# A change to a kernel

A Trainium2 kernel in raw Bass. Each change is traced through the code before it is run; then its result is given, and at the end why.

## The inputs

From the reference program:

~~~python
D_MODEL = 1024
BATCH = 1
SEQ = 2048
DEPTH = 2
N_MIXERS = 2
N_A_LAYERS = (DEPTH + 1) // 2
N_B_LAYERS = DEPTH // 2
BLOCK_Q = 128
RMS_EPS = 1e-6
N_BUCKETS = 32
MAX_DISTANCE = 128
N_BIAS_COLS = 16
A_HEADS = 16
A_HEAD_DIM = D_MODEL // A_HEADS
A_WIDTH = A_HEADS * A_HEAD_DIM
A_Q_RANK = D_MODEL // 4
A_KV_RANK = D_MODEL // 8
IDX_HEADS = 8
IDX_DIM = 64
TOPK_MAX = 256
A_IN = A_Q_RANK + A_KV_RANK + IDX_DIM + IDX_HEADS + A_WIDTH
B_HEADS = 8
B_HEAD_DIM = D_MODEL // (2 * B_HEADS)
B_WIDTH = B_HEADS * 2 * B_HEAD_DIM
B_IN = 4 * B_WIDTH
kernel_name = "hybrid_dsa_diffattn_adaln_block"
_drawn_inputs = setup_inputs
def setup_inputs(seed: int = 0) -> dict:
    key = jax.random.key(seed)
    ks = iter(jax.random.split(key, 32))
    def nrm(shape, fan_in, scale=1.0):
        return jax.random.normal(next(ks), shape, jnp.float32) * (scale * fan_in ** -0.5)
    def gain(shape):
        return 1.0 + 0.05 * jax.random.normal(next(ks), shape, jnp.float32)
    na, nbl = N_A_LAYERS, N_B_LAYERS
    return {
        "x": jax.random.normal(next(ks), (BATCH, SEQ, D_MODEL), jnp.float32),
        "c": jax.random.normal(next(ks), (BATCH, D_MODEL), jnp.float32),
        "rel_bias": 0.5 * jax.random.normal(next(ks), (N_BUCKETS, N_BIAS_COLS), jnp.float32),
        "mod_w": nrm((DEPTH, D_MODEL, 3 * D_MODEL), D_MODEL, 0.5),
        "mod_b": 0.02 * jax.random.normal(next(ks), (DEPTH, 3 * D_MODEL), jnp.float32),
        "pre_g": gain((DEPTH, D_MODEL)),
        "post_g": gain((DEPTH, D_MODEL)),
        "a_w_in": nrm((na, D_MODEL, A_IN), D_MODEL),
        "a_q_norm": gain((na, A_Q_RANK)),
        "a_kv_norm": gain((na, A_KV_RANK)),
        "a_kidx_norm": gain((na, IDX_DIM)),
        "a_w_uq": nrm((na, A_Q_RANK, A_WIDTH), A_Q_RANK),
        "a_w_qidx": nrm((na, A_Q_RANK, IDX_HEADS * IDX_DIM), A_Q_RANK),
        "a_w_uk": nrm((na, A_HEADS, A_KV_RANK, A_HEAD_DIM), A_KV_RANK),
        "a_w_uv": nrm((na, A_HEADS, A_KV_RANK, A_HEAD_DIM), A_KV_RANK),
        "a_w_out": nrm((na, A_WIDTH, D_MODEL), A_WIDTH),
        "b_w_in": nrm((nbl, D_MODEL, B_IN), D_MODEL),
        "b_lam_q1": 0.1 * jax.random.normal(next(ks), (nbl, B_HEAD_DIM), jnp.float32),
        "b_lam_k1": 0.1 * jax.random.normal(next(ks), (nbl, B_HEAD_DIM), jnp.float32),
        "b_lam_q2": 0.1 * jax.random.normal(next(ks), (nbl, B_HEAD_DIM), jnp.float32),
        "b_lam_k2": 0.1 * jax.random.normal(next(ks), (nbl, B_HEAD_DIM), jnp.float32),
        "b_subln": gain((nbl, 2 * B_HEAD_DIM)),
        "b_w_out": nrm((nbl, B_WIDTH, D_MODEL), B_WIDTH),
    }
def setup_inputs(seed=0):
    import zlib
    import numpy as np
    out = dict(_drawn_inputs(seed))
    spreads = {}
    factors = {'a_q_norm': 2.947,
     'a_kv_norm': 2.897,
     'a_kidx_norm': 2.892,
     'b_lam_q1': 5.671,
     'b_lam_k1': 8.0,
     'b_lam_q2': 8.0,
     'b_lam_k2': 8.0,
     'b_subln': 3.864}
    for name, (base, spread) in spreads.items():
        noise = np.random.default_rng([zlib.crc32(name.encode()), seed]).standard_normal(out[name].shape)
        drawn = base * np.exp(spread * noise) if base else spread * noise
        out[name] = __import__('jax').numpy.asarray(drawn.astype(out[name].dtype))
    for name, factor in factors.items():
        out[name] = (out[name] * factor).astype(out[name].dtype)
    return out
~~~

## The kernel

This version passes the check below. Parts that the changes do not touch are left out, as marked.

~~~python
import math
from contextlib import ExitStack
import concourse.bass as bass
import numpy as np
from concourse import mybir
F32 = mybir.dt.float32
F32R = mybir.dt.float32r
BF16 = mybir.dt.bfloat16
U16 = mybir.dt.uint16
I32 = mybir.dt.int32
ALU = mybir.AluOpType
ACT = mybir.ActivationFunctionType
AX = mybir.AxisListType
ds = bass.ds
P = 128
T = 2048
D = 1024
KD = D // P
NB = T // P
# ... lines 20 to 22 left out
NBUCKETS, MAXDIST, NMAPS = 32, 128, 16
NEG = -1.0e30
LOWEST = -3.0e38
QR, KVR, ID, IH = D // 4, D // 8, 64, 8
SMALL = QR + KVR + ID + IH
TOPK = 256
HD = 64
LAMBDA_INIT = 0.8 - 0.6 * math.exp(-0.3)
# ... lines 31 to 51 left out
class Stage:
    def __init__(self, nc, sems, name):
        self.nc, self.sems, self.name, self.ctx, self.own = nc, sems, name, ExitStack(), []
# ... lines 55 to 58 left out
    def sb(self, name, shape, dt):
        return self.ctx.enter_context(self.nc.sbuf_tensor(f"{self.name}_sb_{name}", shape, dt))
    def ps(self, name, shape, dt=F32):
        return self.ctx.enter_context(self.nc.psum_tensor(f"{self.name}_ps_{name}", shape, dt))
    def sem(self, name):
        self.own.append(self.sems.new(f"{self.name}_sem_{name}"))
        return self.own[-1]
# ... lines 66 to 120 left out
        block = st.block()
        ALL_SMALL = 16 * 8
        @block.sync
        def _(sp):
            sp.dma_start(c[:], ins["c"].rearrange("b (k p) -> p (b k)", p=P), allow_slow_non_contiguous=True).then_inc(c_in, 16)
            modulation.load(sp, w, w_in, w_used, ins["mod_w"], EARLY[:2])
            sp.dma_start(modulation.bcol[:], ins["mod_b"].rearrange("l (k p) -> p l k", p=P), allow_slow_non_contiguous=True).then_inc(small_in, 16)
            sp.dma_start(modulation.preg[:], ins["pre_g"].rearrange("l (k p) -> p l k", p=P), allow_slow_non_contiguous=True).then_inc(small_in, 16)
            sp.dma_start(relb[:], ins["rel_bias"]).then_inc(small_in, 16)
            sp.dma_start(onehot[:], ins["onehot"]).then_inc(small_in, 16)
            for j, name in enumerate(("b_lam_q1", "b_lam_k1", "b_lam_q2", "b_lam_k2")):
                sp.dma_start(lams[:, j], ins[name][0].partition_broadcast(P)).then_inc(small_in, 16)
            for n in (2, 3):
                l, third, half = chunk_place(EARLY[n])
                sp.wait_ge(w_used, n - 1)
                c0 = third * D + half * 512
                sp.dma_start(w[:, n % 2], ins["mod_w"][l].rearrange("(k p) n -> p k n", p=P)[:, :, c0:c0 + 512]).then_inc(w_in[n % 2], 16)
            sp.wait_ge(bias_done, 1)
            sp.dma_start(bias_dram, bvec[:].unsqueeze(1).to_broadcast([NMAPS, P, 384])).then_inc(stored, 16)
            sp.wait_ge(stored, 16)
        @block.scalar
        def _(act):
            act.wait_ge(c_in, 16)
            nc.scalar.activation(cact[:], c[:], ACT.Silu).then_inc(c_ready, 1)
            act.wait_ge(lam_dot, 2)
            nc.scalar.activation(lexp[:], ldot[:], ACT.Exp).then_inc(lam_exp, 1)
        @block.tensor
        def _(pe):
            pe.wait_ge(c_ready, 1)
            modulation.multiply(nc, pe, w, w_in, w_used, EARLY, pcol, None)
            pe.wait_ge(small_in, ALL_SMALL)
            nc.tensor.matmul(pbias[0:NMAPS, 0:384], relb[:], onehot[:], start=True, stop=True).then_inc(bias_mm, 1)
# ... lines 153 to 172 left out
def stage_input(nc, sems, name, x_dram, ada, layer, ident, hT):
    hT_hi, hT_lo = hT
    with Stage(nc, sems, name) as st:
# ... lines 176 to 183 left out
        eps_set, squared, rooted, inverted, normed, turned, scaled, split_hi, split_lo = (
            st.sem(n) for n in ("eps_set", "squared", "rooted", "inverted", "normed", "turned", "scaled", "split_hi", "split_lo"))
        idle_sp = st.sem("idle_sp")
        block = st.block()
# ... lines 188 to 194 left out
        def _(pool):
            st.start_at_one(pool)
            nc.gpsimd.memset(eps[:], EPS).then_inc(eps_set, 1)
        @block.sync
        def _(sp):
            def load(g, u):
                sp.dma_start(x[:, u], x_dram[ds(g * 512, 512), :].rearrange("(j p) n -> p j n", p=P)).then_inc(x_in[u], 16)
            def step(g, u, last):
                if not isinstance(g, int) or g + 2 < G:
                    sp.wait_ge(normed, g * 4 + 5)
                    sp.sem_inc(idle_sp, 1)
                    load(g + 2, u)
            for j in range(4):
                sp.dma_start(x[:, 0, j], x_dram[j * P:(j + 1) * P, :]).then_inc(x_in[0], 16)
            load(1, 1)
            groups(sp, step)
# ... lines 211 to 237 left out
        def _(pe):
            def step(g, u, last):
                for k in range(KD):
                    pe.wait_ge(normed, g * 4 + 5)
                    pe.wait_ge(scaled, g * KD + 1)
                    for j in range(4):
                        m = nc.tensor.transpose(pt[:, k, j * P:(j + 1) * P], xn[:, j, k * P:(k + 1) * P], ident[:])
                    m.then_inc(turned, 1)
            groups(pe, step)
        @block.vector
        def _(dve):
            def step(g, u, last):
                dve.wait_ge(rooted, g + 2)
                dve.wait_ge(normed, g * 4 + 1)
                nc.vector.reciprocal(rs[:], sd[:]).then_inc(inverted, 1)
                dve.wait_ge(inverted, g + 2)
                dve.wait_ge(turned, g * KD + 1)
                for j in range(4):
                    nc.vector.tensor_scalar(xn[:, j], x[:, u, j], rs[:, j:j + 1], None, ALU.mult).then_inc(normed, 1)
                for k in range(KD):
                    dve.wait_ge(scaled, g * KD + k + 2)
                    nc.vector.tensor_copy(hT_hi[:, k, ds(g * 512, 512)], h[:, k % 2]).then_inc(split_hi, 1)
                    dve.wait_ge(split_hi, g * KD + k + 2)
                    nc.vector.tensor_tensor(hT_lo[:, k, ds(g * 512, 512)], h[:, k % 2], hT_hi[:, k, ds(g * 512, 512)],
                                            ALU.subtract).then_inc(split_lo, 1)
            groups(dve, step)
class Job:
    def __init__(self, kind, xT, KB, weights, units, scale, hi_dram, lo_dram=None):
        self.kind, self.xT, self.KB, self.weights, self.pairs, self.scale = kind, xT, KB, weights, units // 2, scale
        self.hi_dram, self.lo_dram, self.split = hi_dram, lo_dram, kind == "split"
def stage_project(nc, sems, name, jobs):
    KBMAX = max(job.KB for job in jobs)
    with Stage(nc, sems, name) as st:
        VKB = max(job.KB for job in jobs if job.kind == "values") if any(job.kind == "values" for job in jobs) else 0
        w = st.sb("w", [P, 2, KBMAX, P], F32)
        w_hi, w_lo = (st.sb(n, [P, 2, KBMAX, P], F32R) for n in ("w_hi", "w_lo"))
# ... lines 274 to 276 left out
        w_hi_done, w_lo_done, summed, left_hi, left = (st.sem(n) for n in ("w_hi_done", "w_lo_done", "summed", "left_hi", "left"))
# ... lines 278 to 284 left out
        block = st.block()
# ... lines 286 to 295 left out
        def _(sp):
            def load(job, i, u):
                sp.dma_start(w[:, u, 0:job.KB], job.weights(i * 2 + u)).then_inc(w_in[u], 16)
            def store(job, i, u, n):
                for g in range(G):
                    sp.wait_ge(left, n * 4 + (1 + CREDIT + g + 1))
                    sp.sem_inc(idle_sp, 1)
                    for dram, buf in ([(job.hi_dram, o_hi), (job.lo_dram, o_lo)] if job.split else [(job.hi_dram, o_lo)]):
                        if job.kind == "values":
                            t0 = u * (T // 2) + g * 2 * P
                            dst = dram[t0:t0 + 2 * P, ds(i * (2 * P), 2 * P)].rearrange("(j p) e -> p j e", p=P)
                            src = buf[:, g].rearrange("p (j e) -> p j e", j=2)
                        else:
                            dst, src = dram[ds((i * 2 + u) * P, P), g * 512:(g + 1) * 512], buf[:, g]
# ... lines 310 to 328 left out
        def _(pool):
# ... lines 330 to 332 left out
            def split_weights(job, i, n0):
                for u in range(2):
                    n = n0 + u
                    pool.wait_ge(w_in[u], (i + (base[jobs.index(job)] // 2 + 1)) * 16 + 1)
                    if job.kind == "values":
                        hi, lo = (values_weights(x, job, i)[:, :, u * P:(u + 1) * P] for x in (v_hi, v_lo))
                        pool.wait_ge(summed, n0 * 4 + 1)
                    else:
                        hi, lo = (x[:, u, 0:job.KB] for x in (w_hi, w_lo))
# ... lines 342 to 348 left out
        def _(pe):
            def unit(c, job, i, u, n):
                xT_hi, xT_lo = job.xT
                KB = job.KB
# ... lines 353 to 374 left out
        def _(act):
            def unit(c, job, i, u, n):
                each = 32 if job.split else 16
                for g in range(G):
                    act.wait_ge(stored[g], (i * 2 + u) * each + (1 + store_base[c]))
                    act.wait_ge(summed, n * 4 + (1 + CREDIT + g + 1))
                    if job.split:
                        nc.scalar.activation(o_hi[:, g].bitcast(F32R), acc[:, u, g], ACT.Copy, scale=job.scale).then_inc(left_hi, 1)
                    else:
                        nc.scalar.activation(o_lo[:, g], acc[:, u, g], ACT.Silu if job.kind == "silu" else ACT.Copy, scale=job.scale).then_inc(left_hi, 1)
            units(act, unit)
        @block.vector
        def _(dve):
            def unit(c, job, i, u, n):
                for g in range(G):
                    if g == 0 and not job.split:
                        dve.wait_ge(left, n * 4 + (1 + CREDIT))
                    dve.wait_ge(left_hi, n * 4 + (g + 2))
                    if job.split:
                        nc.vector.scalar_tensor_tensor(o_lo[:, g], acc[:, u, g], job.scale, o_hi[:, g], ALU.mult, ALU.subtract).then_inc(left, 1)
                    else:
                        dve.sem_inc(left, 1)
            units(dve, unit)
def stage_narrow(nc, sems, ins, hT, ident, widx, cqT, ckvT, kidxT):
    hT_hi, hT_lo = hT
    with Stage(nc, sems, "narrow") as st:
        w = st.sb("w", [P, 2, SMALL], F32)
        w_hi, w_lo = (st.sb(n, [P, KD, SMALL], F32R) for n in ("w_hi", "w_lo"))
# ... lines 403 to 411 left out
        gains_in, consts, w_hi_done, w_lo_done, summed, squared, rooted, inverted, normed, turned, left_hi, left_lo, chain = (
# ... lines 413 to 415 left out
        block = st.block()
# ... lines 417 to 439 left out
        def _(pool):
            for j, (a, b) in enumerate(segs):
                nc.gpsimd.memset(inv_n[:, j:j + 1], 1.0 / (b - a)).then_inc(consts, 1)
            for k in range(KD):
                pool.wait_ge(w_in[k % 2], 16 * (k // 2 + 1))
                nc.gpsimd.tensor_copy(w_hi[:, k], w[:, k % 2]).then_inc(w_hi_done, 1)
                pool.wait_ge(w_hi_done, k + 1)
                nc.gpsimd.tensor_tensor(w_lo[:, k], w[:, k % 2], w_hi[:, k], ALU.subtract).then_inc(w_lo_done, 1)
# ... lines 448 to 497 left out
        def _(dve):
# ... lines 499 to 506 left out
            for tb in range(NB):
# ... lines 508 to 516 left out
                if tb >= 2:
                    dve.wait_ge(turned, tb - 1)
                for j, (a, b) in enumerate(segs):
                    nc.vector.tensor_scalar(norm[:, tb % 2, a:b], acc[:, tb % 2, a:b], rs[:, j:j + 1], None, ALU.mult).then_inc(normed, 1)
                nc.vector.tensor_scalar(widx[:, tb], acc[:, tb % 2, SMALL - IH:SMALL], IH ** -0.5 * ID ** -0.5, None,
                                        ALU.mult).then_inc(normed, 1)
# ... lines 523 to 544 left out
PV_BEFORE = [sum(NPVQ[:r]) for r in range(len(PAIRS) + 1)]
READERS = [[place for place, r in enumerate(PAIRS) if NPVQ[place] > c] for c in range(G)]
def pieces(b, i):
# ... lines 548 to 554 stand in the diff
    NCHUNK = M * BEFORE[NB]
    NQUAD = BEFORE[NB]
    NPV = PV_BEFORE[-1]
# ... lines 558 to 560 left out
    NSPLIT = M * sum(SPLIT)
# ... lines 562 to 565 left out
    with Stage(nc, sems, name) as st:
# ... lines 567 to 570 left out
        near, near_next = (st.sb(n, [P, M, NEAR], F32) for n in ("near", "near_next"))
        near_mask = st.sb("near_mask", [P, NM, NEAR], F32) if V2 else None
        lg = st.sb("lg", [P, LR, T], F32)
        lg2 = st.sb("lg2", [P, LR2, T], F32) if M == 2 else None
# ... lines 575 to 577 left out
        mx = st.sb("mx", [P, NB, M, 8], F32)
        negm = st.sb("negm", [P, NB, M], F32)
        rec, ratio = (st.sb(n, [P, NB], F32) if M == 2 else None for n in ("rec", "ratio"))
        s_ps, t_ps, o_ps = st.ps("s", [P, SR, 512]), st.ps("t", [P, TR, 4, P]), st.ps("o", [P, OR, 512])
        k_in, near_in, near_done, s_done, s_left, dve_chain, max_done, exp_done, mixed, mix_chain, turned, t_left, pv_quad, half_done, o_left, masked, mx_set = (
            st.sem(n) for n in ("k_in", "near_in", "near_done", "s_done", "s_left", "dve_chain", "max_done", "exp_done", "mixed", "mix_chain",
# ... lines 584 to 589 stand in the diff
            r, late = divmod(p - LAG - 2, 2)
            if not 0 <= r < NPAIR:
                return []
# ... lines 593 to 595 left out
        def walk(engine, place):
            for p in range(TAIL):
                place(0, p, None)
            with engine.Fori(0, heads - 1) as h:
# ... lines 600 to 603 left out
            for p in range(TAIL, NB):
                place(heads - 1, p, None)
# ... lines 606 to 610 left out
        def _(sp):
            def load_q(h, r):
                cols = slice(PAIRS[r] * PAIR, (PAIRS[r] + 1) * PAIR)
                if V2:
                    rows = ds(h * HD, HD)
                    sp.dma_start(q[:, r % QS, 0].bitcast(F32), q_dram[0:2, rows, cols]).then_inc(q_in[r % QS], 16)
                    for part in range(2):
                        sp.dma_start(q[(1 - part) * HD:(2 - part) * HD, r % QS, 1].bitcast(F32), q_dram[part, rows, cols]).then_inc(q_in[r % QS], 16)
                else:
                    sp.dma_start(q[:, r % QS], q_dram[0, ds(h * P, P), cols]).then_inc(q_in[r % QS], 16)
            def load_k(h, piece):
                keys = slice(piece * (T // KPIECES), (piece + 1) * (T // KPIECES))
                dst = k[:, ds(h % 2, 1), keys].rearrange("p o t -> p (o t)")
# ... lines 624 to 630 left out
            def load_v(h, c):
                dst = v[:, ds(h % 2, 1), 4 * c:4 * c + 4].rearrange("p o j e -> p (o j) e")
                sp.dma_start(dst, v_dram[c * 512:(c + 1) * 512].rearrange("(j p) e -> p j e", p=P)[:, :, ds(h * width, width)]).then_inc(v_in[c], 16)
            def store(h, r):
# ... lines 635 to 637 left out
                sp.dma_start(o_dram[ds(h * width, width), cols], o_sb[0:width, r % OS]).then_inc(o_stored[r % OS], 16)
            def step(h, r, before, following):
                if h is not None:
                    sp.wait_ge(s_done, h * NCHUNK + M * BEFORE[2 * r + 2])
# ... lines 642 to 648 left out
                if r == 0 and h is not None:
                    sp.wait_ge(near_done, h + 1)
                    sp.sem_inc(idle_sp, 1)
                    load_near(h if following is None else following)
                for head, n in ((before, r + NPAIR), (h, r)):
                    if head is not None and 0 <= n - 3 < NPAIR:
                        store(head, n - 3)
                if r >= KPIECES and h is not None and following is not None:
# ... lines 657 to 664 left out
                load_q(0, r)
            for c in range(4):
# ... lines 667 to 672 stand in the diff
                for r in range(3):
                    step(h + 1, r, h, h + 2)
            for r in range(3, NPAIR):
                step(heads - 2, r, None, heads - 1)
            for r in range(3):
                step(heads - 1, r, heads - 2, None)
            for r in range(3, NPAIR):
                step(heads - 1, r, None, None)
            for r in range(3):
                step(None, r, heads - 1, None)
            for u in range(OS):
                sp.wait_ge(o_stored[u], 1 + heads * NPAIR // OS * 16)
            sp.wait_ge(near_in, (heads + 1) * 16 * M)
        if V2:
            @block.gpsimd
            def _(pool):
                with pool.Fori(0, heads) as h:
                    pool.wait_ge(near_done, h + 1)
                    for p in range(NB):
                        if with_mask(p):
                            n, b = NMASKED[p], ORDER[p]
                            used = [x for x in range(p) if with_mask(x) and NMASKED[x] == n - NM]
                            if used:
                                pool.wait_ge(s_left, SR + h * NCHUNK + BEFORE[used[0] + 1])
# ... lines 697 to 702 stand in the diff
            pe.sem_inc(t_left, TR)
            pe.sem_inc(o_left, OR)
            if V2:
                pe.wait_ge(mx_set, 2)
            def logits(h, p, i, slot):
# ... lines 708 to 713 left out
                pe.wait_ge(s_left, h * NCHUNK + n + M)
# ... lines 715 to 783 left out
        def _(dve):
# ... lines 785 to 789 left out
            def logits(h, p, i, m):
                b, n, c0 = ORDER[p], chunk_no(p, i, m), i * 512
                dst, slot, top = (lg, p % LR, mx[:, p, m]) if m == 0 else (lg2, p % LR2, mx[:, p, m])
# ... lines 793 to 902 left out
KEYS = mask_offset(NB)
# ... lines 904 to 914 left out
        block = st.block()
        @block.sync
        def _(sp):
            for part in range(2):
                rows = slice(part * ID, (part + 1) * ID)
                sp.dma_start(k_hh[rows].bitcast(F32), kidxT[0]).then_inc(k_in, 16)
                sp.dma_start(k_ll[rows].bitcast(F32), kidxT[1]).then_inc(k_in, 16)
            for i, b in enumerate(SELECTING):
                if i >= 4:
                    sp.wait_ge(scored, 2 * IH * (i // 2 - 1))
                for part in range(2):
                    sp.dma_start(q[part * ID:(part + 1) * ID, i % 4].bitcast(F32),
                                 qidx[part].rearrange("(h d) t -> d h t", d=ID)[:, :, b * P:(b + 1) * P]).then_inc(q_in[i % 4], 16)
        @block.gpsimd
        def _(pool):
            nc.gpsimd.memset(causal[:], 0.0).then_inc(causal_step, 1)
            pool.wait_ge(causal_step, 1)
            nc.gpsimd.affine_select(out=causal[:], in_=causal[:], compare_op=ALU.is_ge, fill=LOWEST, base=0,
                                    pattern=[[-1, P]], channel_multiplier=1).then_inc(causal_step, 1)
        @block.tensor
        def _(pe):
            pe.wait_ge(k_in, 64)
            for n, (i, b, h) in enumerate(units):
                if h == 0:
                    pe.wait_ge(q_in[i % 4], 32 * (i // 4 + 1))
                if n >= 2:
                    pe.wait_ge(relued, n - 1)
                for a, z in chunks(b):
                    out = s_ps[:, n % 2, a:z]
                    nc.tensor.matmul(out, q[:, i % 4, h], k_hh[:, a:z], start=True, stop=False)
                    x = nc.tensor.matmul(out, q[:, i % 4, h], k_ll[:, a:z], start=False, stop=True)
                x.then_inc(scored, 1)
        @block.scalar
        def _(act):
            for n, (i, b, h) in enumerate(units):
                act.wait_ge(scored, n + 1)
                if n >= 2:
                    act.wait_ge(summed, n - 1)
                nc.scalar.activation(relu[:, n % 2, 0:(b + 1) * P], s_ps[:, n % 2, 0:(b + 1) * P], ACT.Relu).then_inc(relued, 1)
# ... lines 954 to 984 left out
def stage_select(nc, sems, ins, scores, junk, threshold, modulation, ada, gp_dram, cqT, ckvT, qT, kT, v):
# ... lines 986 to 995 left out
    with Stage(nc, sems, "select") as st:
        cq_hi, cq_lo = (st.sb(n, [P, 2, T], F32R) for n in ("cq_hi", "cq_lo"))
        ckv_hi, ckv_lo = (st.sb(n, [P, T], F32R) for n in ("ckv_hi", "ckv_lo"))
        w, w_hi, w_lo = (st.sb(n, [P, 2, 2 * P], t) for n, t in (("w", F32), ("w_hi", F32R), ("w_lo", F32R)))
# ... lines 1000 to 1004 left out
        cq_in, ckv_in, w_hi_done, w_lo_done, multiplied, left, hi_done, lo_done, counted_dve, counted_act, chain, tried, mod_used, gate_in, gate_added, gate_done, gate_stored, columns_done = (
# ... lines 1006 to 1008 left out
        block = st.block()
# ... lines 1010 to 1012 left out
        def _(sp):
# ... lines 1014 to 1033 left out
            for t, (x, kind, n, g) in enumerate(TILES):
# ... lines 1035 to 1040 left out
                if kind == "v":
                    sp.wait_ge(left, t + 1)
                    dst = v[g * 2 * P:(g + 1) * 2 * P, n * 2 * P:(n + 1) * 2 * P].rearrange("(j p) e -> p j e", p=P)
                    sp.dma_start(dst, o_plain[:, t % RO].rearrange("p (j e) -> p j e", j=2)).then_inc(stored[t % RO], 16)
                else:
                    sp.wait_ge(lo_done, t + 1)
                    for part, buf in ((0, o_hi), (1, o_lo)):
                        dst = (qT if kind == "q" else kT)[part]
# ... lines 1049 to 1080 left out
        def _(pe):
            def tile(t, x, kind, n, g):
# ... lines 1083 to 1097 left out
                else:
                    cols = slice(g * 512, (g + 1) * 512)
                    for k in range(2 if kind == "q" else 1):
                        hi, lo = (cq_hi[:, k, cols], cq_lo[:, k, cols]) if kind == "q" else (ckv_hi[:, cols], ckv_lo[:, cols])
# ... lines 1102 to 1189 left out
def stage_mask(nc, sems, scores, threshold, mask):
    bits = threshold.bits
    U16_HALVES = lambda t: t[:].bitcast(U16).rearrange("p (n two) -> p n two", two=2)
    with Stage(nc, sems, "mask") as st:
# ... lines 1194 to 1204 left out
        block = st.block()
        @block.scalar
        def _(act):
            def mask_out(n):
                o, N = COLS[PLACES[n]]
                act.wait_ge(kept_done, n + 1)
                nc.scalar.activation(mask[:, o:o + N], kept[:, n % 2, 0:N], ACT.Copy, scale=-NEG, bias=NEG).then_inc(masked, 1)
            for n, i in enumerate(PLACES):
                o, N = COLS[i]
                act.wait_ge(settled, 1 if n < ND else 2)
                if n >= 2:
                    act.wait_ge(summed, n - 1)
                nc.scalar.activation(counted[:, n % 2, 0:N], scores[:, o:o + N], ACT.Sign, bias=minus[:, n:n + 1].bitcast(F32),
                                     accum_out=signs[:, n:n + 1]).then_inc(summed, 1)
                if n >= 2:
                    mask_out(n - 2)
            mask_out(NS - 2)
            mask_out(NS - 1)
        @block.gpsimd
        def _(pool):
            for n, i in enumerate(PLACES):
                nc.gpsimd.memset(size[:, n:n + 1], float(COLS[i][1])).then_inc(sizes, 1)
        @block.vector
        def _(dve):
# ... lines 1229 to 1259 left out
            def take(n):
# ... lines 1261 to 1266 left out
                nc.vector.scalar_tensor_tensor(need[:, n:n + 1], rank[:, h, N - 1:N], 0.5, size[:, n:n + 1], ALU.mult, ALU.add).then_inc(need_step, 1)
                dve.wait_ge(need_step, 2 * n + 1)
                nc.vector.scalar_tensor_tensor(need[:, n:n + 1], signs[:, n:n + 1], -0.5, need[:, n:n + 1], ALU.mult, ALU.add).then_inc(need_step, 1)
                dve.wait_ge(need_step, 2 * n + 2)
                nc.vector.scalar_tensor_tensor(taken[:, h, 0:N], rank[:, h, 0:N], need[:, n:n + 1], equal[:, h, 0:N], ALU.is_le, ALU.mult).then_inc(taken_done, 1)
# ... lines 1272 to 1284 left out
            step(nc.vector.tensor_scalar(size[:], size[:], -0.5, float(TOPK), ALU.mult, ALU.add))
            next_values()
            compare(0)
            for n in range(NS):
                take(n)
# ... lines 1290 to 1300 stand in the diff
        o, gate, scaled = (st.sb(n, [P, NU, 2, GT], F32) for n in ("o", "gate", "scaled"))
        gated = st.sb("gated", [P, 2, 2, GT], F32)
        og_hi, og_lo = (st.sb(n, [P, 2, KD, GT], F32R) for n in ("og_hi", "og_lo"))
        x = st.sb("x", [P, 2, 2, D], F32)
        z, out = (st.sb(n, [P, 2, D], F32) for n in ("z", "out"))
        ysq = st.sb("ysq", [P, D], BF16)
        eps = st.sb("eps", [P, 1], F32)
        ss, sd, rs = (st.sb(n, [P, 2], F32) for n in ("ss", "sd", "rs"))
        if M == 2:
            ones, gcol = st.sb("ones", [P, 1], F32), st.sb("gcol", [P, 1], F32)
            hsq = st.sb("hsq", [P, NU, 2, GT], F32)
# ... lines 1312 to 1320 stand in the diff
        block = st.block()
        def groups(engine, step):
            with engine.Fori(0, NG // 2 - 1) as i:
# ... lines 1324 to 1327 left out
        def after(engine, sem, count):
            if not (isinstance(count, int) and count <= 0):
                engine.wait_ge(sem, count + 1)
        @block.sync
        def _(sp):
            def load(g, par, first):
                for u in range(NU):
# ... lines 1335 to 1337 left out
                    for dram, buf in ((o_dram, o), (gate_dram, gate)):
# ... lines 1339 to 1342 left out
                sp.dma_start(x[:, par], x_dram[ds(g * GT, GT), :].rearrange("(j p) n -> p j n", p=P)).then_inc(x_in[par], 16)
            def step(g, par, last):
                if not isinstance(g, int):
                    load(g + 2, par, False)
                for j in range(2):
# ... lines 1348 to 1360 stand in the diff
            groups(sp, step)
            for j in range(2):
                after(sp, stored[j], NG * 16)
        @block.gpsimd
        def _(pool):
            st.start_at_one(pool)
            nc.gpsimd.memset(eps[:], EPS).then_inc(consts_set, 1)
            if M == 2:
                nc.gpsimd.memset(ones[:], 1.0 / P).then_inc(consts_set, 1)
            def step(g, par, last):
                for j in range(2):
                    if j == 0:
                        pool.wait_ge(x_in[par], 1 + (g + 2 - par) * 8)
                    after(pool, z_done, g * 2 + j + 1)
                    after(pool, stored[j], g * 16)
                    nc.gpsimd.tensor_tensor(out[:, j], z[:, j], x[:, par, j], ALU.add).then_inc(added, 1)
            groups(pool, step)
        @block.tensor
        def _(pe):
            def turn(g, u):
# ... lines 1381 to 1383 left out
                for kk in range(2):
                    for j in range(2):
                        m = nc.tensor.transpose(inv_ps[:, u % 2, kk, j * P:(j + 1) * P], inv_wide[:, j, (2 * u + kk) * P:(2 * u + kk + 1) * P], ident[:])
                m.then_inc(turned, 1)
            def head_sums(g):
                if M == 2:
                    after(pe, h_squared, g * NU + NU)
                    after(pe, h_meaned, g)
                    for k in range(heads):
                        for j in range(2):
                            m = nc.tensor.matmul(head_ps[:, j, k:k + 1], hsq[:, k // 2, k % 2, j * P:(j + 1) * P], ones[:], start=True, stop=True)
                    m.then_inc(h_summed, 1)
            def project(g, par, j, n):
                if n == 0:
                    after(pe, z_done, (g - 1) * 2 + j + 1)
                terms = [(a, b, k) for k in range(KD) for a, b in ((og_hi, w_hi), (og_lo, w_hi), (og_hi, w_lo))]
                for i, (a, b, k) in enumerate(terms):
# ... lines 1401 to 1407 stand in the diff
                    m.then_inc(y_done, 1)
            def step(g, par, last):
                project(g, par, 0, 0)
# ... lines 1411 to 1415 left out
                    turn(g + 1, 1)
                project(g, par, 1, 0)
                if not last:
# ... lines 1419 to 1425 stand in the diff
            groups(pe, step)
        @block.scalar
        def _(act):
            def square_heads(g):
                if M == 2:
                    for u in range(NU):
                        after(act, o_in[u], (g + 1) * 32)
                        after(act, h_summed, g)
                        nc.scalar.activation(hsq[:, u], o[:, u], ACT.Square).then_inc(h_squared, 1)
                    after(act, h_meaned, g + 1)
                    after(act, inverted, g)
# ... lines 1437 to 1442 left out
            def norm(g, j):
# ... lines 1444 to 1448 left out
                nc.scalar.activation(sd[:, j:j + 1], ss[:, j:j + 1], ACT.Sqrt, bias=eps[:], scale=1.0 / D).then_inc(y_rooted, 1)
            def prepare(g, par, norm_between=None):
                square_heads(g)
                for u in range(NU):
                    split_hi(g, par, u)
                    if u == 1 and norm_between is not None:
                        norm(norm_between, 0)
            def step(g, par, last):
                if last:
                    norm(g, 0)
# ... lines 1459 to 1465 stand in the diff
            prepare(0, 0)
            groups(act, step)
        @block.vector
        def _(dve):
            def widen(g):
                l1 = sums.rearrange("p b (h m) -> p b h m", m=M)[:, ds(g * 2, 2), :, 0]
                after(dve, widened, g)
                if M == 2:
                    after(dve, h_meaned, g)
                    nc.vector.scalar_tensor_tensor(lsq[:], l1, EPS, l1, ALU.mult, ALU.mult).then_inc(l_squared, 1)
                    after(dve, l_squared, g + 1)
                    after(dve, h_summed, g + 1)
# ... lines 1478 to 1481 left out
                nc.vector.reciprocal(inv[:], l1).then_inc(inverted, 1)
                after(dve, inverted, g + 1)
                after(dve, turned, g * NU)
                nc.vector.tensor_copy(inv_wide.rearrange("p j (h e) -> p j h e", h=heads),
                                      inv[:].unsqueeze(3).to_broadcast([P, 2, heads, D // heads])).then_inc(widened, 1)
            def scale(g, u):
# ... lines 1488 to 1490 left out
                if M == 2:
                    nc.vector.scalar_tensor_tensor(scaled[:, u], inv_ps[:, u % 2], gcol[:], o[:, u], ALU.mult, ALU.mult).then_inc(scaled_done, 1)
                else:
                    nc.vector.tensor_tensor(scaled[:, u], inv_ps[:, u % 2], o[:, u], ALU.mult).then_inc(scaled_done, 1)
            def gate_unit(g, u):
                after(dve, scaled_done, g * NU + u + 1)
                after(dve, lo_done, g * NU + u - 1)
                nc.vector.tensor_tensor(gated[:, u % 2], scaled[:, u], gate[:, u], ALU.mult).then_inc(gated_done, 1)
            def split_lo(g, par, u):
                after(dve, hi_done, g * NU + u + 1)
                nc.vector.tensor_tensor(og_lo[:, par, 2 * u:2 * u + 2], gated[:, u % 2], og_hi[:, par, 2 * u:2 * u + 2],
                                        ALU.subtract).then_inc(lo_done, 1)
            def norm(g, j):
# ... lines 1504 to 1508 left out
                nc.vector.scalar_tensor_tensor(z[:, j], flat(y_ps[:, j]), rs[:, j:j + 1], gp[:], ALU.mult, ALU.mult).then_inc(z_done, 1)
            def prepare(g, par, norm_between=None):
                for s in range(NU + 1):
# ... lines 1512 to 1516 left out
                    if s == 2 and norm_between is not None:
                        norm(norm_between, 0)
            def step(g, par, last):
                if last:
                    norm(g, 0)
                else:
# ... lines 1523 to 1535 stand in the diff
def stage_identity(nc, sems, ident):
    with Stage(nc, sems, "identity") as st:
        made = st.sem("made")
        block = st.block()
        @block.gpsimd
        def _(pool):
            nc.gpsimd.memset(ident[:], 0.0).then_inc(made, 1)
            pool.wait_ge(made, 1)
            nc.gpsimd.affine_select(out=ident[:], in_=ident[:], compare_op=ALU.not_equal, fill=1.0, base=0,
                                    pattern=[[-1, P]], channel_multiplier=1).then_inc(made, 1)
            pool.wait_ge(made, 2)
def program(nc, ins, out):
    scratch = lambda name, shape: nc.dram_tensor(f"scratch_{name}", shape, F32).ap()
    gp_dram, bias_dram = scratch("gp", (2, P, D)), scratch("bias", (NMAPS, P, 384))
    qT, kT, v = scratch("qT", (2, D, T)), scratch("kT", (2, D, T)), scratch("v", (T, D))
    gateT, oT, x1 = scratch("gateT", (D, T)), scratch("oT", (D, T)), scratch("x1", (T, D))
    cqT, ckvT, kidxT, qidx = scratch("cqT", (2, QR, T)), scratch("ckvT", (2, KVR, T)), scratch("kidxT", (2, ID, T)), scratch("qidx", (2, IH * ID, T))
    sems = Semaphores(nc)
    with ExitStack() as keep:
        sb = lambda ctx, name, shape, dt: ctx.enter_context(nc.sbuf_tensor(name, shape, dt))
        ident, ada, neglam = sb(keep, "ident", [P, P], F32), sb(keep, "ada", [P, 2, 2, KD], F32), sb(keep, "neglam", [P, 1], F32)
        sums, widx = sb(keep, "sums", [P, NB, NMAPS], F32), sb(keep, "widx", [P, NB, IH], F32)
        stage_identity(nc, sems, ident)
        modulation = Modulation(lambda *a: sb(keep, *a))
        stage_modulation(nc, sems, ins, modulation, ada, neglam, bias_dram)
        with ExitStack() as c:
            hT = [sb(c, f"a_{n}", [P, KD, T], F32R) for n in ("hT_hi", "hT_lo")]
            stage_input(nc, sems, "a_in", ins["x"][0], ada, 0, ident, hT)
            win = ins["a_w_in"][0].rearrange("(k p) n -> p k n", p=P)
            stage_project(nc, sems, "a_gate", [Job("silu", hT, KD, lambda n: win[:, :, ds(n * P + SMALL, P)], KD, 1.0, gateT)])
            stage_narrow(nc, sems, ins, hT, ident, widx, cqT, ckvT, kidxT)
        with ExitStack() as m:
            mask = sb(m, "mask", [P, KEYS], BF16)
            with ExitStack() as c:
# ... lines 1570 to 1572 left out
                with ExitStack() as l:
                    cq = [sb(l, f"cq1_{n}", [P, 2, T], F32R) for n in ("hi", "lo")]
# ... lines 1575 to 1577 left out
                        def _(sp):
                            for part in range(2):
                                sp.dma_start(cq[part].bitcast(F32)[:], cqT[part].rearrange("(k p) t -> p k t", p=P)).then_inc(loaded, 16)
                            sp.wait_ge(loaded, 32)
                    stage_project(nc, sems, "a_qidx", [Job("split", cq, 2, lambda n: wqi[:, :, ds(n * P, P)], 4, 1.0, qidx[0], qidx[1])])
                sems.retire()
                stage_score(nc, sems, widx, qidx, kidxT, scores)
                stage_select(nc, sems, ins, scores, mask, threshold, modulation, ada, gp_dram, cqT, ckvT, qT, kT, v)
                stage_mask(nc, sems, scores, threshold, mask)
            sems.retire()
            stage_attention(nc, sems, "a_att", 16, 1, ident, bias_dram, qT, kT, v, oT, sums, mask=mask)
        stage_output(nc, sems, "a_out", 1, ins["x"][0], x1, ins["a_w_out"][0], oT, gateT, gp_dram[0], sums, ident)
        sems.retire()
        with ExitStack() as c:
            hT = [sb(c, f"b_{n}", [P, KD, T], F32R) for n in ("hT_hi", "hT_lo")]
            stage_input(nc, sems, "b_in", x1, ada, 1, ident, hT)
            win = ins["b_w_in"][0].rearrange("(k p) n -> p k n", p=P)
            stage_project(nc, sems, "b_qkgv", [Job("whole", hT, KD, lambda n: win[:, :, ds(n * P, P)], KD, HD ** -0.5, qT[0]),
# ... lines 1596 to 1603 stand in the diff
    import concourse.bacc as bacc
    from concourse.bass_utils import run_bass_kernel_spmd
    nc = bacc.Bacc("TRN2", target_bir_lowering=False, num_devices=1)
    arrays = {name: np.ascontiguousarray(inputs[name]) for name in _INS}
    arrays["onehot"] = bucket_onehot()
    ins = {name: nc.dram_tensor(f"in_{name}", a.shape, mybir.dt.from_np(a.dtype), kind="ExternalInput").ap() for name, a in arrays.items()}
    out = nc.dram_tensor("out_dram", (1, T, D), F32, kind="ExternalOutput").ap()
    program(nc, ins, out[0])
    r = run_bass_kernel_spmd(nc, [{f"in_{name}": a for name, a in arrays.items()}], core_ids=[0])
    return r.results[0]["out_dram"]
~~~

## The check

Each version is built for the chip and then run in the instruction-level simulator with its race detector on. The run must end, and the outputs must be finite and agree with the reference within bounds. A version can fail by a data race, a semaphore race, a deadlock, NaN or inf, wrong values, a read of memory that it has not written, or a refusal by the build. The simulator fills memory that was never written with NaN and refuses most reads of bytes that still belong to an earlier tile. The race detector takes semaphore waits and drains, with what follows from them, as order. Queue order serves between TensorE's matmuls and transposes, except in the row-tile case below; on another engine it does not order a compute instruction's write after an earlier compute instruction's read, whatever the distance. It also counts as data races, when nothing orders them, two engines on one PSUM bank and 32-partition quadrant, reads included; two matmuls from different row tiles of one tiling mode into one bank and quadrant; and two Pool instructions in which different Q7 cores both read or both write the same 16 partitions, the cores being counted from each operand's start partition. A wait on an engine's compute instruction covers its earlier compute instructions. Most reads of SBUF or PSUM bytes last written under another tensor's name are refused, padding included.

## Change 1, to the kernel above

~~~diff
--- before.py
+++ after.py
@@ -548,7 +548,7 @@
     a, z = chunks(b)[i]
     ns = near_start(b)
     return ([(a, min(z, ns), False)] if a < ns else []) + ([(max(a, ns), z, True)] if z > ns else [])
-def stage_attention(nc, sems, name, heads, M, ident, bias_dram, q_dram, k_dram, v_dram, o_dram, sums, mask=None, neglam=None):
+def stage_attention(nc, sems, name, heads, M, ident, bias_dram, q_dram, k_dram, v_dram, o_dram, sums, mask=None, neglam=None, out_weights=None, out_w=None):
     V2 = M == 1
     width = HD if V2 else P
     SR, TR = (2, 4) if V2 else (4, 2)
@@ -584,6 +584,10 @@
                                 "turned", "t_left", "pv_quad", "half_done", "o_left", "masked", "mx_set"))
         q_in, v_in, o_stored = ([st.sem(f"{n}{u}") for u in range(c)] for n, c in (("q_in", QS), ("v_in", 4), ("o_stored", OS)))
         idle_sp, idle_dve, idle_pool = st.sem("idle_sp"), st.sem("idle_dve"), st.sem("idle_pool")
+        if out_weights is not None:
+            out_raw = st.sb("out_raw", [P, 2, D], F32)
+            out_hi_done, out_lo_done = st.sem("out_hi_done"), st.sem("out_lo_done")
+            out_in = [st.sem("out_in0"), st.sem("out_in1")]
         block = st.block()
         chunk_no = lambda p, i, m: M * (BEFORE[p] + i) + m
         def values_here(p):
@@ -667,6 +671,11 @@
                 load_v(0, c)
             for r in range(3):
                 step(0, r, None, 1)
+            if out_weights is not None:
+                for c in range(KD):
+                    if c >= 2:
+                        sp.wait_ge(out_lo_done, c - 1)
+                    sp.dma_start(out_raw[:, c % 2], out_weights[c * P:(c + 1) * P, :]).then_inc(out_in[c % 2], 16)
             with sp.Fori(0, heads - 2) as h:
                 for r in range(3, NPAIR):
                     step(h, r, None, h + 1)
@@ -697,6 +706,15 @@
                             pool.sem_inc(idle_pool, 1)
                             o = mask_offset(b) + near_start(b)
                             nc.gpsimd.tensor_tensor(near_mask[:, n % NM], near[:, 0], mask[:, o:o + NEAR], ALU.add).then_inc(masked, 1)
+        if out_weights is not None:
+            @block.gpsimd
+            def _(pool):
+                out_hi, out_lo = out_w
+                for c in range(KD):
+                    pool.wait_ge(out_in[c % 2], 16 * (c // 2 + 1))
+                    nc.gpsimd.tensor_copy(out_hi[:, c], out_raw[:, c % 2]).then_inc(out_hi_done, 1)
+                    pool.wait_ge(out_hi_done, c + 1)
+                    nc.gpsimd.tensor_tensor(out_lo[:, c], out_raw[:, c % 2], out_hi[:, c], ALU.subtract).then_inc(out_lo_done, 1)
         @block.tensor
         def _(pe):
             pe.sem_inc(s_left, SR)
@@ -1290,11 +1308,11 @@
                 if n + 1 < NS:
                     compare(n + 1)
                 keep(n)
-def stage_output(nc, sems, name, M, x_dram, dst, weights, o_dram, gate_dram, gp_row, sums, ident, subln=None):
+def stage_output(nc, sems, name, M, x_dram, dst, weights, o_dram, gate_dram, gp_row, sums, ident, subln=None, split=None):
     heads, GT, NG, NU = NMAPS // M, 2 * P, T // (2 * P), KD // 2
     with Stage(nc, sems, name) as st:
-        w = st.sb("w", [P, 4, D], F32)
-        w_hi, w_lo = (st.sb(n, [P, KD, D], F32R) for n in ("w_hi", "w_lo"))
+        w = st.sb("w", [P, 4, D], F32) if split is None else None
+        w_hi, w_lo = split if split is not None else (st.sb(n, [P, KD, D], F32R) for n in ("w_hi", "w_lo"))
         gp = st.sb("gp", [P, D], F32)
         inv = st.sb("inv", [P, 2, heads], F32)
         inv_wide = st.sb("inv_wide", [P, 2, D], F32)
@@ -1312,9 +1330,9 @@
             lsq, hms, hsd = (st.sb(n, [P, 2, heads], F32) for n in ("lsq", "hms", "hsd"))
         inv_ps, head_ps = st.ps("inv", [P, 2, 2, GT]), st.ps("head", [P, 2, heads])
         y_ps = st.ps("y", [P, 2, 2, 512])
-        names = ("consts_in", "consts_set", "w_hi_done", "w_lo_done", "inverted", "widened", "turned", "scaled_done", "h_squared", "h_summed", "l_squared",
+        names = ("consts_in", "consts_set", "gcol_set", "w_hi_done", "w_lo_done", "inverted", "widened", "turned", "scaled_done", "h_squared", "h_summed", "l_squared",
                  "h_meaned", "h_rooted", "gated_done", "hi_done", "lo_done", "y_done", "y_squared", "y_rooted", "y_inverted", "z_done", "added")
-        (consts_in, consts_set, w_hi_done, w_lo_done, inverted, widened, turned, scaled_done, h_squared, h_summed, l_squared,
+        (consts_in, consts_set, gcol_set, w_hi_done, w_lo_done, inverted, widened, turned, scaled_done, h_squared, h_summed, l_squared,
          h_meaned, h_rooted, gated_done, hi_done, lo_done, y_done, y_squared, y_rooted, y_inverted, z_done, added) = (st.sem(n) for n in names)
         w_in, o_in, x_in, stored = ([st.sem(f"{n}{u}") for u in range(c)] for n, c in (("w_in", 4), ("o_in", NU), ("x_in", 2), ("stored", 2)))
         idle_sp = st.sem("idle_sp")
@@ -1348,13 +1366,13 @@
                     after(sp, added, g * 2 + j + 1)
                     sp.sem_inc(idle_sp, 1)
                     sp.dma_start(dst[ds(g * GT + j * P, P), :], out[:, j]).then_inc(stored[j], 16)
-            for k in range(4):
+            for k in range(4 if split is None else 0):
                 sp.dma_start(w[:, k], weights[k * P:(k + 1) * P, :]).then_inc(w_in[k], 16)
             load(0, 0, True)
             sp.dma_start(gp[:], gp_row).then_inc(consts_in, 16)
             if M == 2:
                 sp.dma_start(gcol[:], subln.rearrange("o p -> p o"), allow_slow_non_contiguous=True).then_inc(consts_in, 16)
-            for k in range(4, KD):
+            for k in range(4, KD if split is None else 4):
                 after(sp, w_lo_done, k - 3)
                 sp.dma_start(w[:, k % 4], weights[k * P:(k + 1) * P, :]).then_inc(w_in[k % 4], 16)
             load(1, 1, False)
@@ -1401,7 +1419,8 @@
                     if j == 0 and n == 0 and i % 3 == 0:
                         if k % 2 == 0:
                             after(pe, lo_done, g * NU + k // 2 + 1)
-                        after(pe, w_lo_done, k + 1)
+                        if split is None:
+                            after(pe, w_lo_done, k + 1)
                     m = nc.tensor.matmul(y_ps[:, j, n], a[:, par, k, j * P:(j + 1) * P], b[:, k, n * 512:(n + 1) * 512],
                                          start=(i == 0), stop=(i == len(terms) - 1))
                 if n == 1:
@@ -1419,7 +1438,7 @@
                     turn(g + 1, 2)
                     turn(g + 1, 3)
                 project(g, par, 1, 1)
-            after(pe, consts_set, 2 * M - 1)
+            after(pe, consts_set, M)
             head_sums(0)
             for u in range(NU):
                 turn(0, u)
@@ -1459,7 +1478,7 @@
                 else:
                     prepare(g + 1, 1 - par, g)
                 norm(g, 1)
-            for k in range(KD):
+            for k in range(KD if split is None else 0):
                 after(act, w_in[k % 4], 16 * (k // 4 + 1))
                 nc.scalar.activation(w_hi[:, k], w[:, k % 4], ACT.Copy).then_inc(w_hi_done, 1)
             after(act, consts_set, M)
@@ -1523,13 +1542,13 @@
                     widen(g + 1)
                     prepare(g + 1, 1 - par, g)
                 norm(g, 1)
+            for k in range(KD if split is None else 0):
+                after(dve, w_hi_done, k + 1)
+                nc.vector.tensor_tensor(w_lo[:, k], w[:, k % 4], w_hi[:, k], ALU.subtract).then_inc(w_lo_done, 1)
             after(dve, consts_in, 16 * M)
             if M == 2:
-                nc.vector.tensor_scalar(gcol[:], gcol[:], 1.0 - LAMBDA_INIT, None, ALU.mult).then_inc(consts_set, 1)
-                after(dve, consts_set, 3)
-            for k in range(KD):
-                after(dve, w_hi_done, k + 1)
-                nc.vector.tensor_tensor(w_lo[:, k], w[:, k % 4], w_hi[:, k], ALU.subtract).then_inc(w_lo_done, 1)
+                nc.vector.tensor_scalar(gcol[:], gcol[:], 1.0 - LAMBDA_INIT, None, ALU.mult).then_inc(gcol_set, 1)
+                after(dve, gcol_set, 1)
             widen(0)
             prepare(0, 0)
             groups(dve, step)
@@ -1596,8 +1615,10 @@
                                                Job("whole", hT, KD, lambda n: win[:, :, ds(n * P + D, P)], KD, 1.0, kT[0]),
                                                Job("silu", hT, KD, lambda n: win[:, :, ds(n * P + 3 * D, P)], KD, 1.0, gateT),
                                                Job("values", hT, KD, lambda n: win[:, :, ds(n * P + 2 * D, P)], KD, 1.0, v)])
-        stage_attention(nc, sems, "b_att", 8, 2, ident, bias_dram, qT, kT, v, oT, sums, neglam=neglam)
-        stage_output(nc, sems, "b_out", 2, x1, out, ins["b_w_out"][0], oT, gateT, gp_dram[1], sums, ident, subln=ins["b_subln"])
+        with ExitStack() as o:
+            out_w = [sb(o, f"b_out_w_{n}", [P, KD, D], F32R) for n in ("hi", "lo")]
+            stage_attention(nc, sems, "b_att", 8, 2, ident, bias_dram, qT, kT, v, oT, sums, neglam=neglam, out_weights=ins["b_w_out"][0], out_w=out_w)
+            stage_output(nc, sems, "b_out", 2, x1, out, None, oT, gateT, gp_dram[1], sums, ident, subln=ins["b_subln"], split=out_w)
 _INS = ["x", "c", "rel_bias", "mod_w", "mod_b", "pre_g", "post_g", "a_w_in", "a_q_norm", "a_kv_norm", "a_kidx_norm", "a_w_uq",
         "a_w_qidx", "a_w_uk", "a_w_uv", "a_w_out", "b_w_in", "b_lam_q1", "b_lam_k1", "b_lam_q2", "b_lam_k2", "b_subln", "b_w_out"]
 def kernel(**inputs):
~~~

### Trace

1. Hunks in order.
 - `stage_attention` gains `out_weights`, `out_w`.
 - Stage allocations gain `out_raw` [128, 2, 1024] F32 (8 KiB a partition) and four semaphores: `out_hi_done`, `out_lo_done`, `out_in0`, `out_in1`.
 - SP: eight weight loads between `step(0, 2, None, 1)` and the head loop.
 - Pool: a new block that splits each chunk into `out_hi[:, c]`, `out_lo[:, c]`.
 - `stage_output` gains `split`; `w` may be None, `w_hi`/`w_lo` may be the caller's.
 - New semaphore `gcol_set`.
 - SP load loops become empty under `split`.
 - PE drops the `w_lo_done` wait under `split`.
 - PE wait `2 * M - 1` becomes `M`.
 - ACT's `w_hi` loop becomes empty under `split`.
 - DVE's `w_lo` loop moves up and becomes empty under `split`; the gcol scaling increments `gcol_set`.
 - `program` holds `out_w` (two [128, 8, 1024] F32R, 64 KiB) over `b_att` and `b_out`.

2. Python scoping. Does `w_hi, w_lo = split if split is not None else (...)` unpack? The conditional binds over the whole right side; a list of two or a generator of two both unpack. `weights` is None in `b_out`, but it is indexed only inside `range(0)` and `range(4, 4)`. For `a_out`, `split` is None: ranges are 4, `range(4, 8)` and 8 as before. For `a_att`, `out_weights` is None and nothing is added.

3. Space. `b_att` grows by 64 + 8 = 72 KiB a partition. The sizes LR, LR2, QS, OS and the lines 575 to 577 are left out, so the total cannot be formed. `hT` (128 KiB) lives in `with ExitStack() as c:`, and the attention call is dedented out of it, so that space is released. `b_out` sheds `w` (16 KiB) and keeps the same 64 KiB. No overflow shows in the printed lines; it remains a residual risk.

4. Do the attention semaphores start at zero or at one? The new Pool wait is `16 * (c // 2 + 1)` with no added one, so a preset of one would let it pass at 15 real increments. The final `sp.wait_ge(near_in, (heads + 1) * 16 * M)` settles the stage's style: the loop issues one near load per head at `r == 0`, plus an initial one, so heads + 1 loads of M times 16 fill the count exactly. `pool.wait_ge(near_done, h + 1)` agrees. `start_at_one` is printed in the Pool blocks of `stage_input` and `stage_output` but not here; `o_stored` has its own credit. Zero it is.

5. Run the loads and the split. c = 0: slot 0, `out_in0` to 16. c = 1: slot 1, `out_in1` to 16. c = 2: SP waits `out_lo_done >= 1`, then overwrites slot 0. The subtraction of chunk 0 read slot 0 and was the one that incremented; the earlier copy, also a reader, is covered both by the Pool's wait on `out_hi_done` and by a wait on an engine's instruction covering earlier ones. c = 5: SP waits 4, meaning chunk 3 of slot 1. c = 7: waits 6, meaning chunk 5. Pool: c = 2 waits `out_in0 >= 32`, c = 7 waits `out_in1 >= 64`. Per slot semaphore only one DMA is in flight, because chunk c needs chunk c-2 consumed, so the mixed-completion trap that the Trainium skill's DMA page describes for a shared semaphore does not arise.

6. Pool's own dependency: the subtraction reads `out_hi[:, c]`, written by the preceding copy. `pool.wait_ge(out_hi_done, c + 1)` stands between. All operands start at partition 0, so each core keeps to its own 16 partitions. Operands are SBUF only, and the F32 to F32R pair has the form printed in `stage_narrow`. Shapes are [128, 1024] throughout.

7. Can SP's block of waits deadlock? SP halts until `out_lo_done >= 6`, and Pool needs only those SP loads. Under M = 2 the `V2` Pool block is absent, so Pool owes nothing to PE or DVE first. PE, ACT and DVE may idle on SP in the meantime, yet nothing in the new chain waits on them. It ends.

8. Cross-stage order: PE in `b_out` reads `out_w` with no `w_lo_done` wait. Pool's subtractions for c = 6 and 7 have no waiter in `b_att`, since SP's highest wait is 6. So what orders them? The end of the stage's block, whose body is left out. `stage_identity` ends with an explicit `pool.wait_ge(made, 2)`, which raises the doubt. Against it, the printed `stage_input` ends DVE with the last `split_lo` write of `hT_lo` and no wait after it, while the next stage's PE reads `hT`; `stage_mask` likewise ends ACT with `mask_out(NS - 1)`, whose mask Pool reads later. The `hT_lo` writes reach PE only through the block's end, so it orders completed work for DVE. Whether Pool is handled alike is not printed. Nothing printed singles Pool out, and no missing order can be shown.

9. Written bytes and names: c = 0..7 covers all eight rows of both tensors, 1024 wide, under the names `b_out_w_hi` and `b_out_w_lo`, before `b_out` starts. PE reads `b[:, k, n * 512:(n + 1) * 512]`, all inside.

10. The semaphores of `stage_output`, each starting at one by `start_at_one`, as `after` adds one to its count. Old, M = 2: one + eps + ones + gcol = 4; PE waited 4. New: `after(pe, consts_set, 2)` waits 3 = one + eps + ones, all Pool increments. PE reads `ones` in `head_sums` but never `gcol`. M = 1: `M` is 1, equal to the old `2 * 1 - 1`. ACT's `after(act, consts_set, M)` is also 3. DVE: `after(dve, gcol_set, 1)` waits 2 = start plus the scaling. `gcol_set` comes from `st.sem`, hence in `own`. The names string and the tuple both place it third, so the order matches.

11. DVE in the M = 1 case: the `w_lo` loop now precedes the `consts_in` wait. It depends on `w_hi_done` from ACT, which depends on `w_in`; SP issues chunks 0 to 3, then load, gp, then chunks 4 on after `w_lo_done`. No cycle. `gp` is read only in `norm`, after the wait on 17. For M = 2 the wait is 33, covering gp and gcol, before the scaling reads `gcol`.

12. Removed PE wait on `w_lo_done` under `split`: it covered `w_hi` and `w_lo` only, now replaced by the stage boundary; `lo_done` for `og_lo` stays on even k. ACT's loop also gave nothing else: `o_in` and `consts_set` waits remain.

13. Weighing. The new waits and counts all agree. The riskiest new access is PE's read of `out_w` chunks 6 and 7 in `b_out`, closed by the block's end as `stage_input`'s last `split_lo` shows; next comes the unprintable space total for `b_att`. The forecast is a pass, with a space refusal as the likeliest alternative.

Verdict before the run: it passes the check (chance of passing: 79 in 100).

### Result

The version passed the check.

## Why change 1 passed

A near version failed with a semaphore race:

~~~text
SemaphoreRace: DVE (I-21945) increments semaphore 162:b_out_sem_consts_set from 3 to 4 and is not ordered after Activation (I-21735)'s wait for it >= 3, which can be met by Pool (I-21004) (incremented it to 1), Pool (I-21038) (incremented it to 2), Pool (I-21039) (incremented it to 3) and also by Pool (I-21004) (incremented it to 1), Pool (I-21038) (incremented it to 2) and this update: on hardware the wait may pass after either.
~~~

From that version to this one:

~~~diff
--- before.py
+++ after.py
@@ -1331,7 +1331,7 @@
         inv_ps, head_ps = st.ps("inv", [P, 2, 2, GT]), st.ps("head", [P, 2, heads])
         y_ps = st.ps("y", [P, 2, 2, 512])
-        names = ("consts_in", "consts_set", "w_hi_done", "w_lo_done", "inverted", "widened", "turned", "scaled_done", "h_squared", "h_summed", "l_squared",
+        names = ("consts_in", "consts_set", "gcol_set", "w_hi_done", "w_lo_done", "inverted", "widened", "turned", "scaled_done", "h_squared", "h_summed", "l_squared",
                  "h_meaned", "h_rooted", "gated_done", "hi_done", "lo_done", "y_done", "y_squared", "y_rooted", "y_inverted", "z_done", "added")
-        (consts_in, consts_set, w_hi_done, w_lo_done, inverted, widened, turned, scaled_done, h_squared, h_summed, l_squared,
+        (consts_in, consts_set, gcol_set, w_hi_done, w_lo_done, inverted, widened, turned, scaled_done, h_squared, h_summed, l_squared,
          h_meaned, h_rooted, gated_done, hi_done, lo_done, y_done, y_squared, y_rooted, y_inverted, z_done, added) = (st.sem(n) for n in names)
         w_in, o_in, x_in, stored = ([st.sem(f"{n}{u}") for u in range(c)] for n, c in (("w_in", 4), ("o_in", NU), ("x_in", 2), ("stored", 2)))
@@ -1439,5 +1439,5 @@
                     turn(g + 1, 3)
                 project(g, par, 1, 1)
-            after(pe, consts_set, 2 * M - 1)
+            after(pe, consts_set, M)
             head_sums(0)
             for u in range(NU):
@@ -1543,11 +1543,11 @@
                     prepare(g + 1, 1 - par, g)
                 norm(g, 1)
-            after(dve, consts_in, 16 * M)
-            if M == 2:
-                nc.vector.tensor_scalar(gcol[:], gcol[:], 1.0 - LAMBDA_INIT, None, ALU.mult).then_inc(consts_set, 1)
-                after(dve, consts_set, 3)
             for k in range(KD if split is None else 0):
                 after(dve, w_hi_done, k + 1)
                 nc.vector.tensor_tensor(w_lo[:, k], w[:, k % 4], w_hi[:, k], ALU.subtract).then_inc(w_lo_done, 1)
+            after(dve, consts_in, 16 * M)
+            if M == 2:
+                nc.vector.tensor_scalar(gcol[:], gcol[:], 1.0 - LAMBDA_INIT, None, ALU.mult).then_inc(gcol_set, 1)
+                after(dve, gcol_set, 1)
             widen(0)
             prepare(0, 0)
~~~

The place where the near version broke is `consts_set` in `b_out`. With M = 2, `after(act, consts_set, M)` waits for 3. In this version only Pool increments the semaphore: the start, `eps` and `ones`, exactly 3, so one set of increments can meet the wait. The gcol scaling counts on `gcol_set` instead, and PE's wait falls from 4 to 3 through `after(pe, consts_set, M)`.

The near version left the scaling on `consts_set` as a fourth increment. Its message says DVE's step from 3 to 4 is not ordered after Activation's wait for 3, so Pool's three, or two of Pool's plus DVE's, can meet it. That rule comes from the message; the check's text only names a semaphore race as a failure.

The kernel before the change had the same fourth increment, protected by a chain. DVE's `after(dve, consts_set, 3)`, all four increments, preceded the `w_lo` subtractions; SP loaded chunk 4 after `w_lo_done`; ACT's copy of chunk 4 waited for that load; and only then came ACT's wait. `range(KD if split is None else 0)` and `range(4, KD if split is None else 4)` empty those loops, so the chain vanishes. That this chain satisfied the detector is a reading of the code. In the message's alternative the `eps` increment is still included, so harm on a chip is unclear (not run).

The trace in hindsight. The forecast was right. Step 10 decided it: it counts `consts_set` at 3, "all Pool increments", and finds `gcol_set` waited for at 2. It checks sums and does not say that a fourth increment could also meet ACT's wait.

Step 12 is false in "ACT's loop also gave nothing else": with the SP and DVE loops it also placed ACT's `consts_set` wait after all four increments, through its wait for 33 on `w_in[0]`.

Step 13 ranks another access as riskiest and misses this one. Steps 3, 4 and 8 rested on left-out lines: the space total, the initial near load and preset, and the block's end. The pass settles, for build and simulator, that the space suffices and that step 8's order holds.

To carry over. When a change empties loops whose waits also ordered a later wait on a many-engine semaphore, list every increment of that semaphore and check that only one set of them can meet each wait; equal totals are not enough.
